# A change to a kernel

A Trainium2 kernel in Tile for eight cores. Each change is traced through the code before it is run; then its result is given, and at the end why.

## The inputs

From the reference program:

~~~python
D_MODEL = 1024
BATCH = 1
SEQ = 1024
DEPTH = 1
HEAD_DIM = 64
NSA_HEADS = 8
NSA_KV_GROUPS = 2
NSA_HPG = NSA_HEADS // NSA_KV_GROUPS
NSA_WIDTH = NSA_HEADS * HEAD_DIM
CMP_BLOCK = 32
CMP_STRIDE = 16
SLC_BLOCK = 64
SLC_TOPK = 16
WIN = 512
FORCE_SCORE = 1.0e4
DIL_HEADS = 8
DIL_WIDTH = DIL_HEADS * HEAD_DIM
DIL_PATTERNS = ((128, 1), (512, 4), (2048, 16))
Q_BLOCK = 128
RMS_EPS = 1e-6
N_ALIBI_HEADS = NSA_HEADS + DIL_HEADS
C_NSA_Q = NSA_WIDTH
C_NSA_KV = 6 * NSA_KV_GROUPS * HEAD_DIM
C_NSA_GATE = 3 * NSA_HEADS
C_NSA_Z = NSA_WIDTH
C_DIL_QKV = 3 * DIL_WIDTH
C_DIL_Z = DIL_WIDTH
C_MERGE = 2 * D_MODEL
C_IN = C_NSA_Q + C_NSA_KV + C_NSA_GATE + C_NSA_Z + C_DIL_QKV + C_DIL_Z + C_MERGE
kernel_name = 'nsa_dilated_hybrid_block'
_drawn_inputs = setup_float32
def setup_float32(seed: int = 0) -> dict:
    key = jax.random.key(0)
    ks = jax.random.split(key, 13)
    hd = HEAD_DIM
    def nrm(k, shape, scale):
        return jax.random.normal(k, shape, jnp.float32) * scale
    return {
        'x': nrm(ks[0], (BATCH, SEQ, D_MODEL), 1.0),
        'norm_g': 1.0 + nrm(ks[1], (DEPTH, D_MODEL), 0.05),
        'w_in': nrm(ks[2], (DEPTH, D_MODEL, C_IN), D_MODEL ** -0.5),
        'cmp_pos_k': nrm(ks[3], (DEPTH, CMP_BLOCK, hd), 0.1),
        'cmp_w1_k': nrm(ks[4], (DEPTH, CMP_BLOCK, hd, hd), (CMP_BLOCK * hd) ** -0.5),
        'cmp_w2_k': nrm(ks[5], (DEPTH, hd, hd), hd ** -0.5),
        'cmp_pos_v': nrm(ks[6], (DEPTH, CMP_BLOCK, hd), 0.1),
        'cmp_w1_v': nrm(ks[7], (DEPTH, CMP_BLOCK, hd, hd), (CMP_BLOCK * hd) ** -0.5),
        'cmp_w2_v': nrm(ks[8], (DEPTH, hd, hd), hd ** -0.5),
        'w_br_nsa': nrm(ks[9], (DEPTH, NSA_WIDTH, D_MODEL), NSA_WIDTH ** -0.5),
        'w_br_dil': nrm(ks[10], (DEPTH, DIL_WIDTH, D_MODEL), DIL_WIDTH ** -0.5),
        'w_out': nrm(ks[11], (DEPTH, D_MODEL, D_MODEL), D_MODEL ** -0.5),
        'final_g': 1.0 + nrm(ks[12], (D_MODEL,), 0.05),
    }
def setup_float32(seed=0):
    import zlib
    import numpy as np
    out = dict(_drawn_inputs(seed))
    spreads = {}
    factors = {'norm_g': 3.587, 'cmp_pos_k': 8.0, 'cmp_w1_k': 3.6, 'cmp_w2_k': 3.553, 'cmp_pos_v': 5.347}
    for name, (base, spread) in spreads.items():
        noise = np.random.default_rng([zlib.crc32(name.encode()), seed]).standard_normal(out[name].shape)
        drawn = base * np.exp(spread * noise) if base else spread * noise
        out[name] = __import__('jax').numpy.asarray(drawn.astype(out[name].dtype))
    for name, factor in factors.items():
        out[name] = (out[name] * factor).astype(out[name].dtype)
    return out
def setup_inputs():
    return {k: jnp.asarray(v).astype(jnp.bfloat16) for k, v in setup_float32(0).items()}
~~~

## The kernel

This version passes the check below. Parts that the changes do not touch are left out, as marked.

~~~python
import functools
import ml_dtypes
import numpy as np
import concourse.bass as bass
import concourse.tile as tile
from concourse import mybir
from concourse.kernels.custom_comms.operand import DstId, remote_transfer
from concourse.libnrt import (
    TRN2_NUM_CORES_PER_NODE,
    PhysicalAddress,
    get_dma_mask_from_physical,
    logical_to_physical_core_id,
)
BF = mybir.dt.bfloat16
H16 = mybir.dt.float16
F32 = mybir.dt.float32
ACT = mybir.ActivationFunctionType
ALU = mybir.AluOpType
AX = mybir.AxisListType
NEG = -1.0e30
GROUPS = [list(range(8))]
C_KV = 512
C_G = 1280
C_ZN = 1304
C_QD = 1816
C_KD = 2328
C_VD = 2840
C_ZD = 3352
C_MG = 3864
def input_shard_spec():
    return {"x": (None, ("core_a", "core_b", "hbm"), None)}
def _bf(a):
    return np.ascontiguousarray(np.asarray(a, np.float32).astype(ml_dtypes.bfloat16))
def _split3(v):
    v = np.asarray(v, np.float64)
    hi = v.astype(np.float16).astype(np.float64)
    mid = (v - hi).astype(np.float16).astype(np.float64)
    lo = (v - hi - mid).astype(np.float16).astype(np.float64)
    return hi, mid, lo
def _tables():
# ... lines 41 to 53 left out
    def krows(kpos, sel):
        t = np.zeros((35, len(kpos)))
        t[0:3] = (kpos // 128) * 128
        t[3:6] = kpos % 128
        t[6:9] = 1.0
        t[32 + sel] = -64.0
        return t
# ... lines 61 to 63 left out
    u = np.arange(1024)[None, :]
    def mult(d):
        return (
            ((d >= 0) & (d <= 128)).astype(float)
            + ((d >= 0) & (d <= 512) & (d % 4 == 0))
            + ((d >= 0) & (d % 16 == 0))
        )
    a_dil = np.where(mult(q - (u - 896)) > 0, 0.0, NEG)
    m_dil = mult(u - q)
# ... lines 73 to 76 left out
DENSE = [[0], [1], [7, 2], [3, 6], [5, 4]]
WINDOW = [[1, 6], [7, 0], [3], [5, 4], [2]]
PE = mybir.EngineType.PE
SP = mybir.EngineType.SP
DVE = mybir.EngineType.DVE
ACTE = mybir.EngineType.Activation
def _layout(b):
    at, banks = {}, []
    for bi, kbs in enumerate(WINDOW if b == 1 else DENSE):
        off = 0
        for kb in kbs:
# ... lines 88 to 95 left out
    return at, banks
def kernel(tc: tile.TileContext, ins: dict, outs: list) -> None:
    nc = tc.nc
    tabs = _tables()
    names = ("qtab_c", "ktab_c", "ctab_c", "masks_c", "eye_c", "pair_c")
    drams = [nc.inline_tensor(t, name=n) for t, n in zip(tabs, names)]
    with (
        tc.sbuf_pool(name="sb", bufs=1) as sb,
        tc.sbuf_pool(name="wk", bufs=2) as wk,
        tc.psum_pool(name="pb", bufs=2) as pb,
        tc.psum_pool(name="pp", bufs=2) as pp,
        tc.psum_pool(name="ps", bufs=2) as ps,
    ):
        _body(tc, nc, ins, outs, drams, sb, wk, pb, pp, ps)
@functools.cache
def _routes(node_id_4):
    routes = {}
    for core in range(TRN2_NUM_CORES_PER_NODE):
        me = logical_to_physical_core_id(core, node_id_4, trn_type="TRN2")
        first = logical_to_physical_core_id(core - core % 8, node_id_4, trn_type="TRN2")
        routes[me] = (core % 8, first, get_dma_mask_from_physical(me, first))
    return routes
def _to_first(tc, cc, sem, src, dst):
    for arm in tc.SwitchCoreId([mybir.EngineType.Pool], n=2 * TRN2_NUM_CORES_PER_NODE):
        routes = _routes(arm.node_id_4 & 1)
        rank, first, mask = routes[arm.pa.phys]
        pa = PhysicalAddress.from_phys(first)
        cc.remote_dma_fused(
            [
                remote_transfer(
                    dst_ids=[DstId(rid=pa.rid, pnc=pa.pnc)],
                    dma_engine_mask=mask,
                    remote_sem=sem.sem,
                    src=src,
                    dst=dst[:, rank, :],
                )
            ]
        )
        if rank == 0:
            total = sum(bin(m).count("1") for _, to, m in routes.values() if to == first)
            cc.wait_inc(sem, total, acquire=[dst[:]])
def _body(tc, nc, ins, outs, drams, sb, wk, pb, pp, ps):
    region = tc.manual_schedule(engines={SP, PE})
    region.__enter__()
# ... lines 140 to 142 left out
    xo = sb.tile([128, 1024], BF, name="xo")
    nc.sync.dma_start(out=xo[:], in_=x[0])
    g8 = sb.tile([8, 128], BF, name="g8")
    nc.scalar.dma_start(out=g8[:], in_=ins["norm_g"][0].rearrange("(a b) -> a b", a=8))
    wkv = sb.tile([128, 8, 768], BF, name="wkv", tag="wkv")
    wh = sb.tile([128, 8, 192], BF, name="wh")
    nc.sync.dma_start(out=wkv[:, 0:4, :], in_=wv[:, 0:4, C_KV : C_KV + 768])
    pid = nc.sync.partition_id()
    def hcol(base):
        return bass.ds(base + pid * 64, 64)
    for i, base in enumerate([0, C_QD, C_KD]):
        nc.sync.dma_start(out=wh[:, :, i * 64 : (i + 1) * 64], in_=wv[:, :, hcol(base)])
    mhalf = sb.tile([128, 1], F32, name="mhalf")
    nc.vector.memset(mhalf[:], -0.5)
    ident_t = sb.tile([128, 128], H16, name="ident")
    ident = ident_t[:]
    nc.gpsimd.memset(ident, 1.0)
    nc.gpsimd.affine_select(
        ident, ident, pattern=[[-1, 128]], compare_op=ALU.is_equal, fill=0.0, base=0, channel_multiplier=1
    )
    zb = sb.tile([128, 1024], BF, name="zb")
    nc.vector.memset(zb[:], 0.0)
    junk = sb.tile([128, 1024], BF, name="junk")
    ssq = sb.tile([128, 2], F32, name="ssq")
# ... lines 167 to 170 left out
    ms = sb.tile([128, 1], F32, name="ms")
    nc.vector.tensor_scalar(ms[:], ssq[:, 0:1], ssq[:, 1:2], 1e-6, ALU.add, ALU.add)
    rstd = sb.tile([128, 1], F32, name="rstd")
    rstd_i = nc.gpsimd.tensor_tensor(rstd[:], ms[:], mhalf[:], ALU.pow)
    diag = sb.tile([128, 128], H16, name="diag")
    nc.vector.tensor_scalar(diag[:], ident, rstd[:], None, ALU.mult)
    gp = ps.tile([128, 512], F32, name="gp", tag="s")
    nc.tensor.matmul(gp[:, 0:8], lhsT=g8[:], rhs=ident[0:8, 0:8], start=True, stop=True)
    gT = sb.tile([128, 8], F32, name="gT")
    nc.vector.tensor_copy(gT[:], gp[:, 0:8])
    xT = sb.tile([128, 8, 128], H16, name="xT")
    for h in range(2):
        tp = pp.tile([128, 4, 128], F32, name="tp", tag="p")
# ... lines 184 to 196 left out
    wr = sb.tile([128, 8, 67], BF, name="wr")
    wz = sb.tile([128, 8, 128], BF, name="wz")
    qn = sb.tile([128, 1024], H16, name="qn")
    qd = sb.tile([128, 1024], H16, name="qd")
    kd = sb.tile([128, 1024], H16, name="kd")
    kc = sb.tile([128, 64], H16, name="kc")
    ks = sb.tile([128, 1024], H16, name="ks")
    kw = sb.tile([128, 1024], H16, name="kw")
    dump = ps.tile([128, 512], F32, name="dump", tag="s")
    def warm(n):
        for _ in range(n):
            nc.tensor.matmul(dump[:], lhsT=ident, rhs=xo[:, 0:512], start=True, stop=True)
    pt4 = [pb.tile([128, 2, 512], F32, name="pt4%d" % i, tag="b") for i in range(2)]
    pv2 = pp.tile([128, 2, 2, 64], F32, name="pv2", tag="p")
# ... lines 211 to 222 left out
        for kt in kts:
# ... lines 224 to 238 left out
    mk = sb.tile([128, 2048], BF, name="mk")
    nc.sync.dma_start(out=mk[:], in_=masks[:, :])
    a_dil = mk[:, 0:1024]
    m_dil = mk[:, 1024:2048]
# ... lines 243 to 251 left out
    w1 = sb.tile([128, 32, 128], BF, name="w1")
    w2 = sb.tile([128, 128], BF, name="w2")
    with tc.issue_after(rstd_i.ins):
        for p, c in ((slice(0, 64), slice(64, 128)), (slice(64, 128), slice(0, 64))):
            nc.gpsimd.memset(w1[p, :, c], 0.0)
            nc.gpsimd.memset(w2[p, c], 0.0)
    pos = sb.tile([32, 128], BF, name="pos")
    nc.sync.dma_start(out=kc[64:99, :], in_=ctab[:, :])
    for i, n in enumerate(("k", "v")):
        p = slice(i * 64, (i + 1) * 64)
        nc.sync.dma_start(out=w1[p, :, p], in_=ins["cmp_w1_" + n][0].rearrange("l d e -> d l e"))
        nc.sync.dma_start(out=w2[p, p], in_=ins["cmp_w2_" + n][0])
        nc.sync.dma_start(out=pos[:, p], in_=ins["cmp_pos_" + n][0])
    wmg = sb.tile([128, 8, 2048], BF, name="wmg")
    for n in (2, 3, 0, 1):
        nc.sync.dma_start(
            out=wmg[:, :, n * 512 : (n + 1) * 512], in_=wv[:, :, C_MG + n * 512 : C_MG + (n + 1) * 512]
        )
    a_slc_t = sb.tile([128, 1024], BF, name="a_slc")
    a_win_t = sb.tile([128, 640], BF, name="a_win")
    a_cmp_t = sb.tile([128, 512], BF, name="a_cmp")
    t_diag_t = sb.tile([128, 128], BF, name="t_diag")
    t_far_t = sb.tile([128, 128], BF, name="t_far")
    t_cmp_t = sb.tile([128, 1024], BF, name="t_cmp")
    t_dil_t = sb.tile([128, 1024], BF, name="t_dil")
    a_slc, a_win, a_cmp = a_slc_t[:], a_win_t[:], a_cmp_t[:]
    t_diag, t_far, t_cmp, t_dil = t_diag_t[:], t_far_t[:], t_cmp_t[:], t_dil_t[:]
    def tri(o, i, pattern, op, base, cm):
        nc.gpsimd.affine_select(o, i, pattern=pattern, compare_op=op, fill=NEG, base=base, channel_multiplier=cm)
    def build_masks():
        nc.gpsimd.memset(a_slc[:, 0:896], 0.0)
        nc.gpsimd.memset(a_win[:, 128:512], 0.0)
        tri(a_slc[:, 896:1024], zb[:, 0:128], [[-1, 128]], ALU.is_ge, 0, 1)
        tri(a_win[:, 512:640], zb[:, 0:128], [[-1, 128]], ALU.is_ge, 0, 1)
        tri(a_win[:, 0:128], zb[:, 0:128], [[1, 128]], ALU.is_gt, 0, -1)
        tri(t_diag, zb[:, 0:128], [[1, 128]], ALU.is_ge, 0, -1)
        tri(t_far, zb[:, 0:128], [[-1, 128]], ALU.is_gt, 0, 1)
        for i in range(8):
            tri(a_cmp[:, i * 64 : (i + 1) * 64], zb[:, 0:64], [[-16, 64]], ALU.is_ge, 128 * i - 31, 1)
        tri(t_cmp, zb[:], [[1, 1024]], ALU.is_ge, -31, -16)
        nc.gpsimd.tensor_scalar(t_dil, m_dil, 0.0, NEG, ALU.is_equal, ALU.mult)
    xa = [sb.tile([128, 8, 512], H16, name="xa%d" % i, tag="xa%d" % i) for i in range(2)]
    cT = sb.tile([128, 1056], H16, name="cT")
    vkv = sb.tile([128, 8, 128], H16, name="vkv")
    snd = sb.tile([128, 4, 8, 128], H16, name="snd", tag="snd")
    landed = [xa[0][:], xa[1][:], ks[0:64, :], kw[0:64, :], cT[:, 16:1040], vkv[:]]
    with tc.collective(replica_groups=GROUPS, shared_outs=landed, sems=6) as cc:
        sems = cc.sems
        for h in range(2):
            cc.remote_dma_broadcast_einops(
                xa[h][:],
                xT[:, 4 * h : 4 * h + 4, :].rearrange("p a b -> p (a b)"),
# ... lines 304 to 306 left out
        for h in range(2):
            cc.wait_inc(sems[h], 16, acquire=[xa[h][:]])
        pq = [pp.tile([128, 512], F32, name="pq0", tag="p"), ps.tile([128, 512], F32, name="pq1", tag="s")]
        pkd = ps.tile([128, 512], F32, name="pkd", tag="s")
        nc.vector.memset(qd[96:99, :], 0.0)
        def xcols(ch, kt):
            return xa[kt // 4][:, ch * 4 : (ch + 1) * 4, (kt % 4) * 128 : (kt % 4) * 128 + 128]
        def q_half(ch, kh):
            for kt in range(4 * kh, 4 * kh + 4):
                nc.tensor.matmul(pq[ch][:], lhsT=wh[:, kt, 0:128], rhs=xcols(ch, kt), start=kt == 0, stop=kt == 7)
        def k_half(kh):
            for kt in range(4 * kh, 4 * kh + 4):
                for ch in range(2):
                    nc.tensor.matmul(
                        pkd[ch * 64 : (ch + 1) * 64, :],
                        lhsT=wh[:, kt, 128:192],
                        rhs=xcols(ch, kt),
                        start=kt == 0,
                        stop=kt == 7,
                    )
# ... lines 327 to 333 left out
        def evac(ch):
            c = slice(ch * 512, (ch + 1) * 512)
            nc.scalar.copy(kd[0:64, c], pkd[64 * ch : 64 * ch + 64, :])
            nc.vector.tensor_scalar(qd[0:64, c], pq[ch][64:128, :], 0.125, None, ALU.mult)
        def dup(o, i, eng):
            eng(o, i.unsqueeze(1).to_broadcast([o.shape[0], 4] + list(i.shape[1:])))
        kv4 = sb.tile([128, 4, 128], H16, name="kv4")
        kv2 = sb.tile([128, 2, 2, 64], H16, name="kv2")
# ... lines 342 to 365 left out
        for sem, dst in list(zip(sems, landed))[2:]:
            cc.wait_inc(sem, 16, acquire=[dst])
    with tc.issue_after(rstd_i.ins):
        build_masks()
    for ch in range(2):
        nc.scalar.mul(qn[0:64, ch * 512 : (ch + 1) * 512], pq[ch][0:64, :], 0.125)
    mx = sb.tile([128, 8, 4], F32, name="mx")
    nm = sb.tile([128, 8, 4], H16, name="nm")
    def rowmax(*parts):
        st = pb.tile([128, 1024], F32, name="st", tag="b")
# ... lines 376 to 387 left out
        for i, (q, k, b, qb, nb, strip, s0) in enumerate(parts):
            n = nb * 128
            scr = wk.tile([128, 1024], BF, name="scr", tag="scr")
# ... lines 391 to 400 left out
    def max_prep(b0, nbr, qc):
        rs = slice(4 * qc, 4 * qc + 4)
        m = mx[:, rs, b0 : b0 + nbr]
        with tc.high_priority():
            nc.vector.scalar_tensor_tensor(nm[:, rs, b0 : b0 + nbr], m, -1.0e27, m, ALU.is_gt, ALU.mult)
    def max_rows(q, b0, nbr, qc):
        mt = ps.tile([128, 512], F32, name="mt", tag="s")
        for i in range(4):
            nc.tensor.matmul(
                mt[0:nbr, i * 128 : (i + 1) * 128],
                lhsT=nm[:, 4 * qc + i, b0 : b0 + nbr],
                rhs=ident,
                start=True,
                stop=True,
            )
        nc.scalar.copy(q[96 : 96 + nbr, qc * 512 : (qc + 1) * 512], mt[0:nbr, :])
    va = sb.tile([128, 3, 8, 65], H16, name="va")
    vc = sb.tile([64, 65], H16, name="vc")
# ... lines 419 to 423 left out
    tz = sb.tile([128, 2, 4, 3], F32, name="tz")
    szT = sb.tile([128, 1024], H16, name="szT")
    held = {}
    def row_proj(q4, a):
        if a == 0:
            held["r"] = pp.tile([128, 4, 128], F32, name="pr", tag="p")
# ... lines 430 to 442 left out
        t3 = wk.tile([128, 4, 3], F32, name="t3", tag="t3")
# ... lines 444 to 453 left out
    def z_proj(ch, a):
        if a == 0:
            held["z"] = pp.tile([128, 512], F32, name="pz", tag="p")
        pz = held["z"]
        for kt in range(2 * a, 2 * a + 2):
# ... lines 459 to 463 left out
        tzT = wk.tile([128, 512], F32, name="tzT", tag="scr")
        nc.scalar.activation(tzT[:], pz[:], ACT.Tanh, scale=0.5)
        nc.vector.scalar_tensor_tensor(szT[:, c], tzT[:], 1.0, pz[:], ALU.add, ALU.mult)
    def compress():
        z65 = sb.tile([128, 65], H16, name="z65")
        nc.gpsimd.memset(z65[:], 0.0)
        pst = ps.tile([128, 512], F32, name="pst", tag="s")
# ... lines 471 to 473 left out
        hp = ps.tile([128, 512], F32, name="hp", tag="s")
# ... lines 475 to 487 left out
        cb = sb.tile([128, 2], F32, name="cb")
        hb = sb.tile([128, 63], F32, name="hb")
        nc.vector.tensor_copy(cb[:], hp[:, 0:65:64])
        nc.vector.tensor_scalar(hb[:], hp[:, 1:64], cb[:, 0:1], cb[:, 1:2], ALU.add, ALU.add)
        hsq = sb.tile([128, 63], F32, name="hsq")
# ... lines 493 to 495 left out
        ht = sb.tile([128, 63], F32, name="ht")
        nc.scalar.activation(ht[:], hsq[:], ACT.Tanh, scale=0.7978845608028654)
        nc.vector.tensor_scalar(ht[:], ht[:], 0.5, 0.5, ALU.mult, ALU.add)
        hg = sb.tile([128, 63], H16, name="hg")
        nc.vector.tensor_tensor(hg[:], ht[:], hb[:], ALU.mult)
        yield
        cp = ps.tile([128, 2, 64], F32, name="cp", tag="s")
# ... lines 503 to 507 left out
    def cmp_max(qc):
        rs = slice(4 * qc, 4 * qc + 4)
        cm = ps.tile([128, 4, 64], F32, name="cm", tag="s")
        for i in range(4):
            qb = 4 * qc + i
            nc.tensor.matmul(
                cm[:, i, :], lhsT=qn[0:73, qb * 128 : (qb + 1) * 128], rhs=kc[0:73, :], start=True, stop=True
            )
        cms = wk.tile([128, 4, 64], F32, name="cms", tag="cms")
        nc.vector.scalar_tensor_tensor(
# ... lines 518 to 520 left out
            a_cmp[:, qc * 256 : (qc + 1) * 256].rearrange("p (a b) -> p a b", a=4),
            ALU.mult,
            ALU.add,
        )
        nc.vector.tensor_reduce(mx[:, rs, 2:3], cms[:], AX.X, ALU.max)
    oacc = sb.tile([128, 2, 4, 64], F32, name="oacc")
    obd = sb.tile([128, 2, 4, 64], H16, name="obd")
    obn = sb.tile([128, 2, 4, 64], H16, name="obn")
    gate_of = {0: 1, 1: 2, 2: 0}
    def halves(t, h):
        return t.rearrange("p (r h i) -> p r h i", h=2, i=64)[:, :, h, :]
    ptd = [sb.tile([128, 2560], BF, name="ptd%d" % i) for i in range(2)]
    ptw = [sb.tile([128, 2560], BF, name="ptw%d" % i) for i in range(2)]
    ptc = [sb.tile([64, 512], BF, name="ptc%d" % i) for i in range(2)]
    for b, tiles in ((0, ptd), (1, ptw)):
        at, banks = _layout(b)
        for t in tiles:
            for bi, (kbs, lo, hi, off) in enumerate(banks):
                if lo:
                    nc.gpsimd.memset(t[:, bi * 512 : bi * 512 + lo], 0.0)
                if hi < off:
                    nc.gpsimd.memset(t[:, bi * 512 + hi : bi * 512 + off], 0.0)
    class Attend:
        def __init__(self, q, k, b, h):
            self.q, self.k, self.b, self.h = q, k, b, h
            self.pt = {0: ptd, 3: ptd, 1: ptw, 2: ptc}[b][h]
            self.at, self.banks = _layout(b)
            if b == 2:
                self.at, self.banks = {0: (0, 0, 0, 8)}, [([0], 0, 512, 512)]
            self.np = 64 if b == 2 else 128
            self.op = None
        def scores(self, bi):
            b, h, np_ = self.b, self.h, self.np
            kbs, lo, hi, _ = self.banks[bi]
            qh = halves(self.q[0:99, :], h)
            if bi % 2 and not (b == 3 and h == 0):
                sp = pb.tile([128, 512], F32, name="sp2", tag="b")
            else:
                sp = pp.tile([128, 512], F32, name="sp", tag="p")
            for kb in kbs:
                _, off, r0, r1 = self.at[kb]
                if b != 2:
                    off += 64 * (kb - r0)
                    r0 = kb
                    if b == 1:
                        r1 = min(8, kb + 5)
                n = r1 - r0
                so = sp[0:np_, off : off + 64 * n].rearrange("p (r i) -> p r i", i=64)
                nc.tensor.matmul(
                    so, lhsT=self.k[0:99, kb * 128 : kb * 128 + np_], rhs=qh[:, r0:r1, :], start=True, stop=True
                )
                adds = []
                if b == 3:
                    adds.append((0, n, halves(t_dil, h)[:, 0:n, :]))
                elif b == 2:
                    adds.append((0, n, halves(t_cmp, h)))
                else:
                    adds.append((0, 1, t_diag[:, 64 * h : 64 * h + 64].unsqueeze(1)))
                    if b == 1 and kb + 4 < 8:
                        adds.append((n - 1, n, t_far[:, 64 * h : 64 * h + 64].unsqueeze(1)))
                for c0, c1, m in adds:
                    nc.tensor.matmul(
                        so[:, c0:c1, :],
                        lhsT=ident[:, 0:np_],
                        rhs=m,
                        start=False,
                        stop=True,
                        skip_group_check=True,
                    )
            base = bi * 512
            nc.scalar.activation(self.pt[0:np_, base + lo : base + hi], sp[0:np_, lo:hi], ACT.Exp)
            if b == 3:
                for kb in kbs:
                    _, off, r0, r1 = self.at[kb]
                    o = base + off + 64 * (kb - r0)
                    pv = self.pt[:, o : o + 64 * (r1 - kb)].rearrange("p (r i) -> p r i", i=64)
                    nc.vector.tensor_tensor(pv, pv, halves(m_dil, h)[:, 0 : r1 - kb, :], ALU.mult)
        def values(self, j):
            if self.op is None:
                self.op = ps.tile([128, 4, 65], F32, name="op", tag="s")
            kp = 63 if self.b == 2 else 128
            kbs = [kb for kb, (_, _, r0, r1) in self.at.items() if r0 <= 2 * j < r1]
            for wi, kb in enumerate(kbs):
                bi, off, r0, _ = self.at[kb]
                o = 512 * bi + off + 64 * (2 * j - r0)
                v = vc[0:63, :] if self.b == 2 else va[:, {0: 0, 1: 1, 3: 2}[self.b], kb, :]
                nc.tensor.matmul(
                    self.op[:, j, :],
                    lhsT=self.pt[0:kp, o : o + 128],
                    rhs=v,
                    start=wi == 0,
                    stop=wi == len(kbs) - 1,
                )
        def finish(self, first=False, last=False):
            op, b, h = self.op, self.b, self.h
            r = wk.tile([128, 4, 1], F32, name="r", tag="r", bufs=4)
            if b in (0, 1):
                nc.vector.reciprocal(r[:], op[:, :, 64:65])
            else:
                nc.vector.tensor_scalar(r[:], op[:, :, 64:65], 1e-30, None, ALU.max)
                nc.vector.reciprocal(r[:], r[:])
            rb = r[:].to_broadcast([128, 4, 64])
            if b == 3:
                nc.vector.tensor_tensor(obd[:, h], op[:, :, 0:64], rb, ALU.mult)
                return
            g = gate_of[b]
            nc.vector.scalar_tensor_tensor(r[:], r[:], 1e30, tz[:, h, :, g : g + 1], ALU.min, ALU.mult)
            if first:
                nc.vector.tensor_tensor(oacc[:, h], op[:, :, 0:64], rb, ALU.mult)
            else:
                t = wk.tile([128, 4, 64], F32, name="t", tag="t")
                nc.vector.tensor_tensor(t[:], op[:, :, 0:64], rb, ALU.mult)
                o = obn if last else oacc
                nc.vector.tensor_tensor(o[:, h], oacc[:, h], t[:], ALU.add)
    def transposed(ob, h, p):
        to = ps.tile([128, 4, 128], H16, name="to", tag="s")
        for j in range(4):
            nc.tensor.transpose(to[p, j, :], ob[:, h, j, :], ident)
        return to[p].rearrange("p j (a i) -> p (j a) i", a=2)
    smg = sb.tile([128, 16, 128], BF, name="smg")
    def merge_gate(n, d):
        if d == 0:
            held["m"] = pp.tile([128, 4, 128], F32, name="pm", tag="p")
        pm = held["m"]
        if d < 4:
            c0 = n * 512 + d * 128
            for kt in range(8):
                nc.tensor.matmul(
                    pm[:, d, :], lhsT=wmg[:, kt, c0 : c0 + 128], rhs=xT[:, kt, :], start=kt == 0, stop=kt == 7
                )
        if d < 3:
            return
        c = slice(4 * n, 4 * n + 4)
        tmg = wk.tile([128, 4, 128], BF, name="tmg", tag="tmg")
        nc.scalar.activation(tmg[:], pm[:], ACT.Tanh, scale=0.5)
        nc.gpsimd.tensor_scalar(smg[:, c], tmg[:], 0.5, 0.5, ALU.mult, ALU.add)
    def mix(main, fill):
        idle = 0.0
        for pe, dve, f in main:
            f()
            idle += dve - pe
            while fill and idle >= fill[0][0] / 2:
                t, g = fill.pop(0)
                g()
                idle -= t
    def maxima(*parts):
        nb = sum(p[4] for p in parts)
        return (0.066 * nb, 0.139 * nb + 0.2 * len(parts), lambda: rowmax(*parts))
    def run(f, *a):
        return lambda: f(*a)
# ... lines 671 to 675 left out
    def steps():
        with tc.high_priority():
            next(comp, None)
    dil = [(qd, kd, 3, qb, qb + 1, a_dil, 1024) for qb in range(8)]
    slc = [(qn, ks, 0, qb, qb + 1, a_slc, 1024) for qb in range(8)]
    win = [(qn, kw, 1, qb, min(qb + 1, 5), a_win, 640) for qb in range(8)]
    gates = [(0.53, run(merge_gate, n, d)) for n in (2, 3, 0, 1) for d in range(4)]
    main = [maxima(dil[0], dil[1]), maxima(dil[2], dil[3])] + [maxima(dil[qb]) for qb in range(4, 8)]
    main.insert(2, (0, 0.1, run(max_prep, 3, 1, 0)))
    main.insert(5, (0.26, 0.1, run(max_rows, qd, 3, 1, 0)))
    main.append((0, 0.1, run(max_prep, 3, 1, 1)))
    main += [maxima(slc[qb], win[qb]) for qb in range(4)]
    main.insert(12, (0.26, 0.1, run(max_rows, qd, 3, 1, 1)))
# ... lines 689 to 696 left out
    oTd = sb.tile([128, 8, 128], H16, name="oTd")
    orcd = sb.tile([128, 8, 128], H16, name="orcd")
    oTn = [sb.tile([128, 8, 64], H16, name="oTn%d" % h) for h in range(2)]
    orcn = [sb.tile([128, 8, 64], H16, name="orcn%d" % h) for h in range(2)]
    ya = [sb.tile([128, 8, 512], BF, name="ya%d" % h, tag=("wkv", "snd")[h]) for h in range(2)]
    for t in ya:
        nc.gpsimd.memset(t[:], 0.0)
    landed = [orcd[64:128], orcn[0][0:64], orcn[1][0:64], ya[0][:], ya[1][:]]
    wbr = []
    for i, n in ((1, "dil"), (0, "nsa")):
        w = sb.tile([128, 4, 1024], BF, name="wbr_" + n, tag="xa%d" % i)
        nc.sync.dma_start(out=w[:], in_=ins["w_br_" + n][0].rearrange("(j p) c -> p j c", p=128))
        wbr.insert(0, w)
    wo = sb.tile([128, 8, 1024], BF, name="wo")
    nc.sync.dma_start(out=wo[:], in_=ins["w_out"][0].rearrange("(kt p) c -> p kt c", p=128))
    xr = sb.tile([128, 2, 512], BF, name="xr")
    fg = sb.tile([128, 512], BF, name="fg")
    for j in range(2):
        p = slice(64 * j, 64 * j + 64)
        c = slice(512 * j, 512 * j + 512)
        nc.sync.dma_start(out=xr[p], in_=x[0, :, c].rearrange("(h i) f -> i h f", h=2))
        nc.sync.dma_start(out=fg[p, :], in_=ins["final_g"][c].partition_broadcast(64))
    pairm = sb.tile([128, 128], F32, name="pairm")
    nc.sync.dma_start(out=pairm[:], in_=pair[:, :])
    md = sb.tile([128, 8, 128], H16, name="md")
    with tc.collective(replica_groups=GROUPS, shared_outs=landed, sems=5) as cc:
        sems = cc.sems
        def send(i, o, src):
            cc.remote_dma_broadcast_einops(o, src, remote_sem=sems[i], rearrange="R p S f -> S p R f")
            cc.wait_inc(sems[i], 16, acquire=[o])
        def gate(k):
            for _ in range(min(k, len(gates))):
                gates.pop(0)[1]()
        def ship_dil(h):
            to = transposed(obd, h, slice(64, 128))
            nc.vector.tensor_tensor(oTd[64:128, :, 64 * h : 64 * h + 64], to, halves(szT[64:128, :], h), ALU.mult)
        dl[1].scores(0)
        dl[0].values(0)
        dl[0].values(1)
        cmp_max(0)
        max_prep(0, 3, 0)
        dl[1].scores(1)
        dl[0].values(2)
        dl[0].values(3)
        dl[0].finish()
        cmp_max(1)
        max_prep(0, 3, 1)
# ... lines 744 to 752 left out
        for j in range(4):
            dl[1].values(j)
        dl[1].finish()
        gate(4)
        ship_dil(1)
        send(0, orcd[64:128], oTd[64:128])
        gate(8)
        def ship(h, between=None):
            to = transposed(obn, h, slice(0, 64))
            if between:
                between()
            nc.vector.tensor_tensor(oTn[h][0:64], to, halves(szT[0:64, :], h), ALU.mult)
            send(1 + h, orcn[h][0:64], oTn[h][0:64])
        pd = pb.tile([128, 8, 128], F32, name="pd", tag="b")
        def branch_dil(ds):
            for d in ds:
                for j in range(4):
                    nc.tensor.matmul(
                        pd[:, d, :],
                        lhsT=wbr[1][:, j, d * 128 : (d + 1) * 128],
                        rhs=orcd[:, 2 * j + 1, :],
                        start=j == 0,
                        stop=j == 3,
                    )
            d = slice(ds[0], ds[-1] + 1)
            nc.vector.tensor_tensor(md[:, d], pd[:, d], smg[:, 8 + ds[0] : 9 + ds[-1], :], ALU.mult)
        class Tail:
            def __init__(self, h):
                self.h = h
                self.hs = slice(64 * h, 64 * h + 64)
            def stack(self):
                o = orcn[self.h]
                nc.vector.tensor_copy(o[64:128, 0:8:2, :], o[0:64, 1:8:2, :])
            def branch(self, a):
                if a == 0:
                    self.pn = pb.tile([128, 2, 8, 64], F32, name="pn", tag="b")
                for d in range(4 * a, 4 * a + 4):
                    for j in range(4):
                        nc.tensor.matmul(
                            self.pn[:, a, d - 4 * a, :],
                            lhsT=wbr[0][:, j, d * 128 : (d + 1) * 128],
                            rhs=orcn[self.h][:, 2 * j, :],
                            start=j == 0,
                            stop=j == 3,
                        )
            def merge(self, a):
                if a == 0:
                    self.mt_ = wk.tile([128, 8, 64], H16, name="mt_", tag="mt_")
                    self.mT = wk.tile([128, 8, 64], H16, name="mT", tag="mT")
                d = slice(4 * a, 4 * a + 4)
                nc.vector.tensor_tensor(self.mt_[:, d], self.pn[:, a, 0:4], smg[:, d, self.hs], ALU.mult)
                nc.vector.tensor_tensor(self.mT[:, d], self.mt_[:, d], md[:, d, self.hs], ALU.add)
            def residual(self):
                self.po = pp.tile([128, 512], F32, name="po", tag="p")
                nc.tensor.matmul(
                    self.po[:], lhsT=ident, rhs=xr[:, self.h], start=True, stop=False, skip_group_check=True
                )
            def project(self, a):
                for kt in range(4 * a, 4 * a + 4):
                    for j in range(2):
                        nc.tensor.matmul(
                            self.po[64 * j : 64 * j + 64, :],
                            lhsT=self.mT[:, kt, :],
                            rhs=wo[:, kt, j * 512 : (j + 1) * 512],
                            start=False,
                            stop=kt == 7,
                            skip_group_check=True,
                        )
            def norm(self):
                self.scale()
                self.send()
            def scale(self):
                h = self.h
                s2 = wk.tile([128, 1], F32, name="s2", tag="s2")
                nc.scalar.activation(
                    junk[:, 512 * h : 512 * h + 512], self.po[:], ACT.Square, scale=1.0 / 32, accum_out=s2[:]
                )
                yf = wk.tile([128, 512], F32, name="yf", tag="yf")
                nc.vector.tensor_tensor(yf[:], self.po[:], fg[:], ALU.mult)
                pq_ = ps.tile([128, 512], F32, name="pq_", tag="s")
                nc.tensor.matmul(pq_[:, 0:1], lhsT=pairm[:], rhs=s2[:], start=True, stop=True)
                m2 = wk.tile([128, 1], F32, name="m2", tag="m2")
                nc.vector.tensor_scalar(m2[:], pq_[:, 0:1], 1e-6, None, ALU.add)
                r2 = wk.tile([128, 1], F32, name="r2", tag="r2")
                nc.gpsimd.tensor_tensor(r2[:], m2[:], mhalf[:], ALU.pow)
                self.yf, self.r2 = yf, r2
            def send(self):
                h, yf, r2 = self.h, self.yf, self.r2
                y = wk.tile([128, 512], BF, name="y", tag="y")
                nc.vector.tensor_scalar(y[:], yf[:], r2[:], None, ALU.mult)
                _to_first(tc, cc, sems[3 + h], y[:], ya[h])
            def store(self):
                h = self.h
                ov = out[0].rearrange("(r h i) (j f) -> h j i r f", h=2, i=64, j=2)
                nc.sync.dma_start(out=ov[h, 0], in_=ya[h][0:64])
                nc.scalar.dma_start(out=ov[h, 1], in_=ya[h][64:128])
        region.__exit__(None, None, None)
        region = tc.manual_schedule(engines={SP, PE, DVE, ACTE})
        region.__enter__()
        c, s_, w = ([Attend(qn, k, b, h) for h in range(2)] for k, b in ((kc, 2), (ks, 0), (kw, 1)))
        tl = [Tail(0), Tail(1)]
        c[0].scores(0)
        s_[0].scores(0)
        s_[0].scores(1)
        for j in range(4):
            c[0].values(j)
        c[0].finish(True)
        for bi in (2, 3, 4):
            s_[0].scores(bi)
        for j in range(4):
            w[0].scores(j)
            s_[0].values(j)
        w[0].scores(4)
        nc.vector.tensor_copy(orcd[0:64, 1:8:2, :], orcd[64:128, 0:8:2, :])
        s_[0].finish()
        c[1].scores(0)
        branch_dil(range(0, 4))
        w[0].values(0)
        w[0].values(1)
        s_[1].scores(0)
        w[0].values(2)
        w[0].values(3)
        w[0].finish(False, True)
        s_[1].scores(1)
        s_[1].scores(2)
        branch_dil(range(4, 8))
        s_[1].scores(3)
        ship(0)
        for j in range(4):
            c[1].values(j)
        s_[1].scores(4)
        c[1].finish(True)
        for j in range(4):
            w[1].scores(j)
            s_[1].values(j)
        w[1].scores(4)
        tl[0].stack()
        tl[0].branch(0)
        tl[0].branch(1)
        tl[0].residual()
        s_[1].finish()
        for j in range(4):
            w[1].values(j)
        tl[0].merge(0)
        tl[0].project(0)
        w[1].finish(False, True)
        ship(1, lambda: tl[0].merge(1))
        tl[0].project(1)
        tl[1].residual()
        tl[1].stack()
        tl[1].branch(0)
        tl[1].branch(1)
        tl[0].scale()
        tl[1].merge(0)
        tl[0].send()
        tl[1].merge(1)
        tl[1].project(0)
        tl[1].project(1)
        tl[1].norm()
        tl[0].store()
        tl[1].store()
        region.__exit__(None, None, None)
~~~

## The check

Each version is built for the chip and then run in the instruction-level simulator with its race detector on. The run must end, and the outputs must be finite and agree with the reference within bounds. A version can fail by a data race, a semaphore race, a deadlock, NaN or inf, wrong values, a read of memory that it has not written, or a refusal by the build. The simulator fills memory that was never written with NaN and refuses most reads of bytes that still belong to an earlier tile. Tile gives a tile its slot at its first write; tiles of one tag take their slots in the order in which the code first writes them, while other ready work may be reordered; a deadlock over slots is found when the kernel is built. The race detector takes semaphore waits and drains, with what follows from them, as order. Queue order serves between TensorE's matmuls and transposes, except in the row-tile case below; on another engine it does not order a compute instruction's write after an earlier compute instruction's read, whatever the distance. It also counts as data races, when nothing orders them, two engines on one PSUM bank and 32-partition quadrant, reads included; two matmuls from different row tiles of one tiling mode into one bank and quadrant; and two Pool instructions in which different Q7 cores both read or both write the same 16 partitions, the cores being counted from each operand's start partition. A wait on an engine's compute instruction covers its earlier compute instructions. Most reads of SBUF or PSUM bytes last written under another tensor's name are refused, padding included.

## Change 1, to the kernel above

~~~diff
--- before.py
+++ after.py
@@ -119,6 +119,10 @@
     for arm in tc.SwitchCoreId([mybir.EngineType.Pool], n=2 * TRN2_NUM_CORES_PER_NODE):
         routes = _routes(arm.node_id_4 & 1)
         rank, first, mask = routes[arm.pa.phys]
+        if rank == 0:
+            total = sum(bin(m).count("1") for r, to, m in routes.values() if to == first and r)
+            cc.wait_inc(sem, total, acquire=[dst[:]])
+            continue
         pa = PhysicalAddress.from_phys(first)
         cc.remote_dma_fused(
             [
@@ -131,9 +135,6 @@
                 )
             ]
         )
-        if rank == 0:
-            total = sum(bin(m).count("1") for _, to, m in routes.values() if to == first)
-            cc.wait_inc(sem, total, acquire=[dst[:]])
 def _body(tc, nc, ins, outs, drams, sb, wk, pb, pp, ps):
     region = tc.manual_schedule(engines={SP, PE})
     region.__enter__()
@@ -273,9 +274,8 @@
     t_diag_t = sb.tile([128, 128], BF, name="t_diag")
     t_far_t = sb.tile([128, 128], BF, name="t_far")
     t_cmp_t = sb.tile([128, 1024], BF, name="t_cmp")
-    t_dil_t = sb.tile([128, 1024], BF, name="t_dil")
     a_slc, a_win, a_cmp = a_slc_t[:], a_win_t[:], a_cmp_t[:]
-    t_diag, t_far, t_cmp, t_dil = t_diag_t[:], t_far_t[:], t_cmp_t[:], t_dil_t[:]
+    t_diag, t_far, t_cmp = t_diag_t[:], t_far_t[:], t_cmp_t[:]
     def tri(o, i, pattern, op, base, cm):
         nc.gpsimd.affine_select(o, i, pattern=pattern, compare_op=op, fill=NEG, base=base, channel_multiplier=cm)
     def build_masks():
@@ -289,7 +289,6 @@
         for i in range(8):
             tri(a_cmp[:, i * 64 : (i + 1) * 64], zb[:, 0:64], [[-16, 64]], ALU.is_ge, 128 * i - 31, 1)
         tri(t_cmp, zb[:], [[1, 1024]], ALU.is_ge, -31, -16)
-        nc.gpsimd.tensor_scalar(t_dil, m_dil, 0.0, NEG, ALU.is_equal, ALU.mult)
     xa = [sb.tile([128, 8, 512], H16, name="xa%d" % i, tag="xa%d" % i) for i in range(2)]
     cT = sb.tile([128, 1056], H16, name="cT")
     vkv = sb.tile([128, 8, 128], H16, name="vkv")
@@ -526,6 +525,7 @@
     oacc = sb.tile([128, 2, 4, 64], F32, name="oacc")
     obd = sb.tile([128, 2, 4, 64], H16, name="obd")
     obn = sb.tile([128, 2, 4, 64], H16, name="obn")
+    obs = sb.tile([128, 2, 4, 64], H16, name="obs")
     gate_of = {0: 1, 1: 2, 2: 0}
     def halves(t, h):
         return t.rearrange("p (r h i) -> p r h i", h=2, i=64)[:, :, h, :]
@@ -570,11 +570,9 @@
                     so, lhsT=self.k[0:99, kb * 128 : kb * 128 + np_], rhs=qh[:, r0:r1, :], start=True, stop=True
                 )
                 adds = []
-                if b == 3:
-                    adds.append((0, n, halves(t_dil, h)[:, 0:n, :]))
-                elif b == 2:
+                if b == 2:
                     adds.append((0, n, halves(t_cmp, h)))
-                else:
+                elif b != 3:
                     adds.append((0, 1, t_diag[:, 64 * h : 64 * h + 64].unsqueeze(1)))
                     if b == 1 and kb + 4 < 8:
                         adds.append((n - 1, n, t_far[:, 64 * h : 64 * h + 64].unsqueeze(1)))
@@ -594,7 +592,12 @@
                     _, off, r0, r1 = self.at[kb]
                     o = base + off + 64 * (kb - r0)
                     pv = self.pt[:, o : o + 64 * (r1 - kb)].rearrange("p (r i) -> p r i", i=64)
-                    nc.vector.tensor_tensor(pv, pv, halves(m_dil, h)[:, 0 : r1 - kb, :], ALU.mult)
+                    md_ = halves(m_dil, h)[:, 0 : r1 - kb, :]
+                    if h == 0 and bi < 3:
+                        nc.gpsimd.tensor_scalar(pv, pv, 1.0e38, None, ALU.min)
+                        nc.gpsimd.tensor_tensor(pv, pv, md_, ALU.mult)
+                    else:
+                        nc.vector.scalar_tensor_tensor(pv, pv, 1.0e38, md_, ALU.min, ALU.mult)
         def values(self, j):
             if self.op is None:
                 self.op = ps.tile([128, 4, 65], F32, name="op", tag="s")
@@ -628,10 +631,10 @@
             if first:
                 nc.vector.tensor_tensor(oacc[:, h], op[:, :, 0:64], rb, ALU.mult)
             else:
-                t = wk.tile([128, 4, 64], F32, name="t", tag="t")
-                nc.vector.tensor_tensor(t[:], op[:, :, 0:64], rb, ALU.mult)
-                o = obn if last else oacc
-                nc.vector.tensor_tensor(o[:, h], oacc[:, h], t[:], ALU.add)
+                t = obn[:, h] if last else wk.tile([128, 4, 64], F32, name="t", tag="t")[:]
+                nc.vector.tensor_tensor(t, op[:, :, 0:64], rb, ALU.mult)
+                if not last:
+                    nc.vector.tensor_tensor(obs[:, h], oacc[:, h], t, ALU.add)
     def transposed(ob, h, p):
         to = ps.tile([128, 4, 128], H16, name="to", tag="s")
         for j in range(4):
@@ -699,8 +702,6 @@
     oTn = [sb.tile([128, 8, 64], H16, name="oTn%d" % h) for h in range(2)]
     orcn = [sb.tile([128, 8, 64], H16, name="orcn%d" % h) for h in range(2)]
     ya = [sb.tile([128, 8, 512], BF, name="ya%d" % h, tag=("wkv", "snd")[h]) for h in range(2)]
-    for t in ya:
-        nc.gpsimd.memset(t[:], 0.0)
     landed = [orcd[64:128], orcn[0][0:64], orcn[1][0:64], ya[0][:], ya[1][:]]
     wbr = []
     for i, n in ((1, "dil"), (0, "nsa")):
@@ -753,14 +754,25 @@
         for j in range(4):
             dl[1].values(j)
         dl[1].finish()
+        for t in ya:
+            nc.gpsimd.memset(t[:], 0.0)
         gate(4)
         ship_dil(1)
         send(0, orcd[64:128], oTd[64:128])
         gate(8)
-        def ship(h, between=None):
-            to = transposed(obn, h, slice(0, 64))
-            if between:
-                between()
+        def ship(h):
+            to = ps.tile([128, 4, 128], F32, name="to", tag="s")
+            for i, ob in enumerate((obs, obn)):
+                for j in range(4):
+                    nc.tensor.matmul(
+                        to[0:64, j, :],
+                        lhsT=ob[:, h, j, :],
+                        rhs=ident,
+                        start=i == 0,
+                        stop=i == 1,
+                        skip_group_check=True,
+                    )
+            to = to[0:64].rearrange("p j (a i) -> p (j a) i", a=2)
             nc.vector.tensor_tensor(oTn[h][0:64], to, halves(szT[0:64, :], h), ALU.mult)
             send(1 + h, orcn[h][0:64], oTn[h][0:64])
         pd = pb.tile([128, 8, 128], F32, name="pd", tag="b")
@@ -808,44 +820,64 @@
                     self.po[:], lhsT=ident, rhs=xr[:, self.h], start=True, stop=False, skip_group_check=True
                 )
             def project(self, a):
-                for kt in range(4 * a, 4 * a + 4):
-                    for j in range(2):
-                        nc.tensor.matmul(
-                            self.po[64 * j : 64 * j + 64, :],
-                            lhsT=self.mT[:, kt, :],
-                            rhs=wo[:, kt, j * 512 : (j + 1) * 512],
-                            start=False,
-                            stop=kt == 7,
-                            skip_group_check=True,
-                        )
-            def norm(self):
-                self.scale()
-                self.send()
+                n = 256 if self.h and a else 512
+                for c in range(0, 512, n):
+                    for kt in range(4 * a, 4 * a + 4):
+                        for j in range(2):
+                            nc.tensor.matmul(
+                                self.po[64 * j : 64 * j + 64, c : c + n],
+                                lhsT=self.mT[:, kt, :],
+                                rhs=wo[:, kt, j * 512 + c : j * 512 + c + n],
+                                start=False,
+                                stop=kt == 7,
+                                skip_group_check=True,
+                            )
             def scale(self):
-                h = self.h
-                s2 = wk.tile([128, 1], F32, name="s2", tag="s2")
-                nc.scalar.activation(
-                    junk[:, 512 * h : 512 * h + 512], self.po[:], ACT.Square, scale=1.0 / 32, accum_out=s2[:]
-                )
-                yf = wk.tile([128, 512], F32, name="yf", tag="yf")
-                nc.vector.tensor_tensor(yf[:], self.po[:], fg[:], ALU.mult)
-                pq_ = ps.tile([128, 512], F32, name="pq_", tag="s")
-                nc.tensor.matmul(pq_[:, 0:1], lhsT=pairm[:], rhs=s2[:], start=True, stop=True)
+                h, n = self.h, 512 if self.h == 0 else 256
+                s2 = wk.tile([128, 2], F32, name="s2", tag="s2")
+                for i in range(512 // n):
+                    c = slice(n * i, n * i + n)
+                    nc.scalar.activation(
+                        junk[:, c], self.po[:, c], ACT.Square, scale=1.0 / 32, accum_out=s2[:, i : i + 1]
+                    )
+                self.pq_ = ps.tile([128, 512], F32, name="pq_", tag="s")
+                for i in range(512 // n):
+                    nc.tensor.matmul(
+                        self.pq_[:, 0:1],
+                        lhsT=pairm[:],
+                        rhs=s2[:, i : i + 1],
+                        start=i == 0,
+                        stop=i == 512 // n - 1,
+                    )
+                r2 = wk.tile([128, 1], F32, name="r2", tag="r2")
                 m2 = wk.tile([128, 1], F32, name="m2", tag="m2")
-                nc.vector.tensor_scalar(m2[:], pq_[:, 0:1], 1e-6, None, ALU.add)
-                r2 = wk.tile([128, 1], F32, name="r2", tag="r2")
+                if h:
+                    self.yf = wk.tile([128, 512], F32, name="yf", tag="yf")
+                    nc.vector.tensor_tensor(self.yf[:, 0:n], self.po[:, 0:n], fg[:, 0:n], ALU.mult)
+                nc.vector.tensor_scalar(m2[:], self.pq_[:, 0:1], 1e-6, None, ALU.add)
+                if h:
+                    nc.vector.tensor_tensor(self.yf[:, n:512], self.po[:, n:512], fg[:, n:512], ALU.mult)
                 nc.gpsimd.tensor_tensor(r2[:], m2[:], mhalf[:], ALU.pow)
-                self.yf, self.r2 = yf, r2
+                self.r2 = r2
             def send(self):
-                h, yf, r2 = self.h, self.yf, self.r2
+                h, r2 = self.h, self.r2
                 y = wk.tile([128, 512], BF, name="y", tag="y")
-                nc.vector.tensor_scalar(y[:], yf[:], r2[:], None, ALU.mult)
+                if h:
+                    nc.vector.tensor_scalar(y[:, 0:288], self.yf[:, 0:288], r2[:], None, ALU.mult)
+                    nc.scalar.mul(y[:, 288:512], self.yf[:, 288:512], r2[:])
+                else:
+                    nc.vector.scalar_tensor_tensor(y[:], self.po[:], r2[:], fg[:], ALU.mult, ALU.mult)
+                self.y = y
                 _to_first(tc, cc, sems[3 + h], y[:], ya[h])
             def store(self):
                 h = self.h
                 ov = out[0].rearrange("(r h i) (j f) -> h j i r f", h=2, i=64, j=2)
-                nc.sync.dma_start(out=ov[h, 0], in_=ya[h][0:64])
-                nc.scalar.dma_start(out=ov[h, 1], in_=ya[h][64:128])
+                for j, eng in enumerate((nc.sync, nc.scalar)):
+                    p = slice(64 * j, 64 * j + 64)
+                    eng.dma_start(out=ov[h, j, :, 0], in_=self.y[p])
+                for j, eng in enumerate((nc.sync, nc.scalar)):
+                    p = slice(64 * j, 64 * j + 64)
+                    eng.dma_start(out=ov[h, j, :, 1:8], in_=ya[h][p, 1:8])
         region.__exit__(None, None, None)
         region = tc.manual_schedule(engines={SP, PE, DVE, ACTE})
         region.__enter__()
@@ -866,49 +898,48 @@
         nc.vector.tensor_copy(orcd[0:64, 1:8:2, :], orcd[64:128, 0:8:2, :])
         s_[0].finish()
         c[1].scores(0)
+        for j in range(4):
+            w[0].values(j)
+        w[0].finish(False, True)
         branch_dil(range(0, 4))
-        w[0].values(0)
-        w[0].values(1)
         s_[1].scores(0)
-        w[0].values(2)
-        w[0].values(3)
-        w[0].finish(False, True)
         s_[1].scores(1)
+        ship(0)
         s_[1].scores(2)
         branch_dil(range(4, 8))
         s_[1].scores(3)
-        ship(0)
         for j in range(4):
             c[1].values(j)
         s_[1].scores(4)
         c[1].finish(True)
+        tl[0].stack()
         for j in range(4):
             w[1].scores(j)
             s_[1].values(j)
+            if j > 1:
+                tl[0].branch(j - 2)
+                tl[0].merge(j - 2)
         w[1].scores(4)
-        tl[0].stack()
-        tl[0].branch(0)
-        tl[0].branch(1)
+        s_[1].finish()
         tl[0].residual()
-        s_[1].finish()
+        tl[0].project(0)
         for j in range(4):
             w[1].values(j)
-        tl[0].merge(0)
-        tl[0].project(0)
         w[1].finish(False, True)
-        ship(1, lambda: tl[0].merge(1))
         tl[0].project(1)
+        ship(1)
+        tl[0].scale()
         tl[1].residual()
+        tl[0].send()
         tl[1].stack()
         tl[1].branch(0)
+        tl[1].merge(0)
         tl[1].branch(1)
-        tl[0].scale()
-        tl[1].merge(0)
-        tl[0].send()
         tl[1].merge(1)
         tl[1].project(0)
         tl[1].project(1)
-        tl[1].norm()
+        tl[1].scale()
+        tl[1].send()
         tl[0].store()
         tl[1].store()
         region.__exit__(None, None, None)
~~~

### Trace

**1. The diff, hunk by hunk.**
- `_to_first`: rank 0 no longer sends. It only waits on `sem`, for a total that leaves out rank 0's mask.
- `t_dil` and its Pool build go. Dilated scores lose the additive mask.
- New `obs` [128,2,4,64] H16, 1 KiB per partition.
- Dilated multiply: clamp at 1e38 and multiply by `m_dil`, on Pool for h=0 and bi<3, else on DVE.
- `finish`: middle branch to `obs`, last branch straight to `obn`.
- The `ya` memsets move inside the second collective.
- `ship` uses eight matmuls into an F32 `to` (tag "s") in place of four transposes.
- `project`, `scale`, `send`, `store`: half-width columns for h=1, `s2` [128,2], tag "yf" for h=1 only, rank 0's own rows stored from `y`.
- The final sequence is reordered.

**2. `_to_first`.** Does the wait total match the increments? Formerly ranks 0..7 all sent. Now the rank 0 arm meets `continue` before `remote_dma_fused`, and the sum has `and r`, so both sides drop the same mask. Slot 0 of `ya` on rank 0 is then filled only by the memset. `store` reads `ya[h][p, 1:8]` and takes row 0 from `self.y[p]`, so the missing slot is not read. Shapes: `ya[h][p, 1:8]` is [64,7,512], and `ov[h, j, :, 1:8]` is i, r, f = [64,7,512]. They agree.

**3. Dilated probabilities.** Can the unmasked entries reach the output? `Exp` of an excluded position may exceed the bf16 range and give inf. The next instruction takes min with 1e38, finite in bf16, and then multiplies by `m_dil`, which is 0 exactly where `mult` is 0. inf becomes 1e38 and then 0. An instruction pair such as `nc.gpsimd.tensor_scalar(pv, pv, ...)` and `nc.gpsimd.tensor_tensor(pv, pv, md_, ...)` starts at partition 0 for every operand, so each Q7 core reads its own partitions. All operands are in SBUF, so Pool can reach them. Closed by the clamp, apart from whether an intermediate inf is itself counted, which these lines do not settle.

**4. `finish`, in numbers.** For head half h the calls are c (`first`), s_ (neither), w (`last`). c writes `oacc[:, h]`. s_ writes `obs[:, h] = oacc + t`. w writes `obn[:, h] = op * rb`. The intended output is therefore obs + obn, where it formerly was `obn` alone. Both are written in full ([128,4,64]) before `ship(h)`: `s_[0].finish()` and `w[0].finish(False, True)` precede `ship(0)`; `s_[1].finish()` and `w[1].finish(False, True)` precede `ship(1)`. No unwritten read follows. The sum is left to the matmuls in `ship`.

**5. `ship`, run by hand.** `to` is [128,4,128] F32: 4·128·4 = 2048 bytes, exactly one bank. The output `to[0:64, j, :]` covers quadrants 0 and 1, columns 128j to 128j+127. The loop is `for i, ob in enumerate((obs, obn))` outside and `for j in range(4)` inside, with `start=i == 0`. Are four groups open at once in one bank and the same quadrants? Yes:
- i=0, j=0: start. Bits of the whole bank in quadrants 0 and 1 are cleared, obs block 0 is written, bits 0–127 set.
- i=0, j=1: start. Every bit of the bank is cleared again, bits 0–127 included; then 128–255 are set.
- i=0, j=2: the same; only 256–383 remain set.
- i=0, j=3: only 384–511 remain set.
- i=1, j=0: no start, bits 0–127 are clear, so obn overwrites obs.
- i=1, j=1 and j=2: clear, overwritten.
- i=1, j=3: bits set, so obn is added.

The Trainium skill's PSUM page states that a `first_mm` matmul clears the bits over the whole 2 KiB bank on the quadrants written, and that a second open group there makes the first one's next matmul overwrite its partial sum, without an error. `skip_group_check=True` also asks the group check to stand aside. Queue order on TensorE makes this the outcome on every schedule.

**6. Size of that effect.** For j=0, 1, 2 the compressed and selected branches vanish, leaving only the window branch: six of eight 128-query blocks in each core's head, for both h and on every core. `oTn` multiplies this by `szT`, broadcasts it, and `branch` projects it into every output column. No later line adds `obs` again. Two of three gated attention branches are lost for three quarters of the tokens, far beyond rounding, and the values stay finite.

**7. Other PSUM accumulations.** Does `project` share the fault? `residual` starts once over [128,512]; `project` never starts, and its columns c to c+n have bits set, so it adds. `pq_[:, 0:1]` is one group with start on i=0 only. `pd` and `pn` keep j innermost, so each group closes before the next start. These hold.

**8. Moved `ya` memset.** Can a peer's write to rank 0's `ya` come before the memset? A peer's `y` needs `orcn` from every core, rank 0's included. Rank 0 sends that from the `send` calls traced after the memset. This chain depends on Pool's emitted order, since Pool is not among the manual engines, so a race is possible but not shown by the lines.

**9. Slots and the tail.** Tag "s" in order: w[0].op, to, c[1].op, s_[1].op, w[1].op, to, pq_. Each is read by DVE before a third is needed. For tag "b", `pd` frees after the second `branch_dil`, before `pn`; `pn` and `sp2` at j=2 and 3 use two slots. `stack` waits on `orcn[0]`, whose `ship(0)` is earlier on PE and DVE, so no cycle appears. `s2[:, 0:1]` alone is written and read for h=0. `y` has two buffers for two live tiles. `yf` is filled in halves 0:256 and 256:512 before `send` reads 0:288 and 288:512.

**10. Weighing.** The memset order and the inf on the way are possibilities. The lost obs blocks in step 5 are certain on every schedule, raise no error, and leave finite numbers. The forecast is a run that ends and disagrees with the reference.

Verdict before the run: it gives wrong values (chance of passing: 3 in 100).

### Result

The version produced NaN or inf.

~~~text
concourse.bass_interp.WorkerFailure: Worker process crashed during simulation: 1 (exit code 1)
Worker 1 raised bass_rust.NonfiniteError: dt.float32@sp_608_set:[[512, 128], [1, 512]]_acted has 1 nonfinite elements, 0.00152587890625%
~~~

## Trying a fix

Worker 1 reports one nonfinite element in the activated float32 tile `sp_608_set`, 128 by 512: 1 of 65536 is 0.00152587890625%. In `scores`, `if b == 2:` ... `elif b != 3:` leaves branch 3 without its additive mask, while its row maxima, likely taken with `a_dil`, cover only allowed positions. An excluded score may then pass about 88.7, so float32 `Exp` gives inf; `ALU.min` with 1.0e38 comes one instruction late. Removing the `t_dil` add set this off. The score must be bounded before `Exp`; a minimum on `sp` does that without restoring `t_dil`, and `m_dil` still zeroes excluded entries. Step 5 found a second fault: in `ship` each `start` clears the bits of the earlier `j`, so each pair must run together.

~~~diff
--- before.py
+++ after.py
@@ -587,4 +587,6 @@
                     )
             base = bi * 512
+            if b == 3:
+                nc.vector.tensor_scalar(sp[0:np_, lo:hi], sp[0:np_, lo:hi], 80.0, None, ALU.min)
             nc.scalar.activation(self.pt[0:np_, base + lo : base + hi], sp[0:np_, lo:hi], ACT.Exp)
             if b == 3:
@@ -763,6 +765,6 @@
         def ship(h):
             to = ps.tile([128, 4, 128], F32, name="to", tag="s")
-            for i, ob in enumerate((obs, obn)):
-                for j in range(4):
+            for j in range(4):
+                for i, ob in enumerate((obs, obn)):
                     nc.tensor.matmul(
                         to[0:64, j, :],
~~~

With the score at most 80, `Exp` gives at most about 5.5e34, finite in float32 and bf16, and multiplication by zero removes it. Allowed scores, already reduced by their maximum, stay below 80. In `ship`, obs and obn of one `j` now add before the next `start`. The minimum adds a DVE use of `sp`, ordered by Tile, and no SBUF. The moved `ya` memset of step 8 remains the main risk: a race with peers' writes may show now. Chance of passing: 66 in 100.

The patched version passed the check.

The run confirms that the check accepts the bounded scores and the paired matmuls together; it tested neither hunk alone, and the patched version was not run on a chip. The patch cures both faults and keeps `t_dil` out. It gives up a direct path from TensorE to `Exp`: each dilated bank, `sp2` ones included, now takes a DVE pass in between. Both 1.0e38 clamps are now needless. That allowed scores stay below 80 rests on `rowmax`, whose lines are partly left out; the output that agreed with the reference speaks for it. The race feared from the moved `ya` memset was not reported.

## Why change 1 failed

The rule comes from the message: a nonfinite activation result stops the run as it is written, whatever a later line does to it. Before the change, the `t_dil` add put about `NEG` on every excluded dilated score, so `Exp` gave 0. The `sp` tile's branch is b == 3 by elimination: no other branch's scores are changed.

For `ship`, the PSUM page of the Trainium skill gives the rule: a group must finish before another group's `start` matmul in its bank and quadrants, which clears its bits. The four transposes there before accumulated nothing.

On a chip, for this inf, only the checker objects: the ScalarE page lets Exp return +Inf without a fault, the min makes it 1e38, finite in bf16, and `m_dil` makes it 0 (not run).

The trace in hindsight. Step 3 reached the place, traced inf to 1e38 to 0, and left open "whether an intermediate inf is itself counted"; step 10 then ranked it a possibility and forecast a run that ends, which this one did not. The check lists NaN or inf among the failures without saying whether one that a later line removes counts; the message shows that it does. The size was never estimated: `norm_g` times 3.587 gives q and k entries near 3.6, so q·k/8 has a spread near 13, and the gap between an excluded and an allowed key about 18; 88.7 is under five of those. The row's maximum lies above most of its allowed keys, so rows with few allowed keys come nearest; this rough figure also leaves out the position terms, whose lines are partly not printed. The dilated Exp also runs before `ship`, so it is met first.

Step 5's bank clearing is sound by the PSUM page, but the first run stopped earlier and the patched version runs each pair together, so its effect was never run. Step 8's race was left as a possibility, and the patched version passed with the memset where the change put it.

To carry over. When a change moves a mask from before an Exp to after it, check whether excluded scores can exceed the subtracted maximum by about 88.7, because this simulator rejects the Exp result itself, before any later clamp.
